# A change to a kernel

A Trainium2 kernel in raw Bass. Each change is traced through the code before it is run; then its result is given, and at the end why.

## The inputs

From the reference program:

~~~python
D_MODEL = 1024
BATCH = 1
SEQ = 256
DEPTH = 2
NORM_EPS = 1e-6
GLA_HEADS = 4
GLA_DV = D_MODEL // 8
GLA_DK = GLA_DV // 2
GLA_LOWRANK = 16
GLA_TAU = 16.0
GLA_CHUNK = 64
NSA_HEADS = 8
NSA_KV_GROUPS = 2
NSA_HEAD_DIM = D_MODEL // 16
CMP_BLOCK = 32
CMP_STRIDE = 16
CMP_HIDDEN = 4 * NSA_HEAD_DIM
SEL_BLOCK = 64
N_SELECT = 8
WINDOW = 512
Q_BLOCK = 128
D_INNER = 2 * D_MODEL
SSM_HEAD_DIM = 64
SSM_HEADS = D_INNER // SSM_HEAD_DIM
SSM_GROUPS = 4
SSM_STATE = 128
CONV_K = 4
SSM_CHUNK = 64
CONV_CH = D_INNER + 2 * SSM_GROUPS * SSM_STATE
FFN_DENSE = ((8 * D_MODEL // 3 + 127) // 128) * 128
N_EXPERTS = 8
TOP_K = 2
FFN_EXPERT = 7 * D_MODEL // 2
N_EVEN = (DEPTH + 1) // 2
N_ODD = DEPTH // 2
HYB_SPLITS = (GLA_HEADS * GLA_DK, GLA_HEADS * GLA_DK, GLA_HEADS * GLA_DV, GLA_LOWRANK, GLA_HEADS * GLA_DV,
              NSA_HEADS * NSA_HEAD_DIM, 6 * NSA_KV_GROUPS * NSA_HEAD_DIM, 3 * NSA_HEADS)
HYB_IN = sum(HYB_SPLITS)
SSM_SPLITS = (D_INNER, CONV_CH, SSM_HEADS)
def setup_inputs(seed=0):
    out = dict(first_inputs(seed))
    for name, value in second_inputs(seed + 1).items():
        if name != "x":
            out[name + "_2"] = value
    return out
def setup_inputs(seed=0):
    import zlib
    import numpy as np
    out = dict(_drawn_inputs(seed))
    spreads = {}
    factors = {'gla_gk_bias': 5.297,
     'nsa_cmp_pe': 4.675,
     'ssm_conv_b': 4.262,
     'ssm_d': 2.986,
     'pre_norm_gain_2': 2.835,
     'post_norm_gain_2': 3.711,
     'b_ada_2': 2.973}
    for name, (base, spread) in spreads.items():
        noise = np.random.default_rng([zlib.crc32(name.encode()), seed]).standard_normal(out[name].shape)
        drawn = base * np.exp(spread * noise) if base else spread * noise
        out[name] = __import__('jax').numpy.asarray(drawn.astype(out[name].dtype))
    for name, factor in factors.items():
        out[name] = (out[name] * factor).astype(out[name].dtype)
    return out
~~~

## The kernel

This version passes the check below. Parts that the changes do not touch are left out, as marked.

~~~python
import math
from collections import namedtuple
from contextlib import ExitStack, nullcontext
import numpy as np
import concourse.bass as bass
from concourse import mybir
F32 = mybir.dt.float32
F32R = mybir.dt.float32r
I32 = mybir.dt.int32
U32 = mybir.dt.uint32
ALU = mybir.AluOpType
ACT = mybir.ActivationFunctionType
AX = mybir.AxisListType
D = 1024
T = 256
NT = 2
KD = 8
# ... lines 18 to 22 left out
QUARTER = 1024
# ... lines 24 to 60 left out
    def tick(self, sem, name, by=1):
        n = self.reached.get(sem.name, 0) + by
        self.reached[sem.name] = n
        self.brought[name] = (sem, n)
        return sem, by
    def when(self, name):
        return (None, 1) if self.known is None else self.known[name]
# ... lines 68 to 77 left out
class Banks:
    def __init__(self, k, turn=range(8), freed=None):
        self.k, self.turn, self.freed = k, list(turn), {} if freed is None else freed
    def only(self, *turn):
        return Banks(self.k, turn, self.freed)
# ... lines 83 to 90 left out
    def hand(self, pe, b, name, freed):
        for event in self.freed.get(b, ()):
            pe.wait_ge(*self.k.when(event))
        self.freed[b] = freed
        self.k.bank_of[name] = b
        return self.k.banks[b]
    def hold_first(self, n):
        held, self.turn = self.turn[:n], self.turn[n:]
# ... lines 99 to 124 left out
    def get(self, *shape):
        n = int(np.prod(shape))
        assert self.at + n <= ARENA, (self.at, n)
        ap = self.arena[:, self.at:self.at + n]
        self.at += n
        if len(shape) == 2:
            ap = ap.rearrange("p (a b) -> p a b", b=shape[1])
        elif len(shape) == 3:
            ap = ap.rearrange("p (a b c) -> p a b c", b=shape[1], c=shape[2])
        return ap
# ... lines 135 to 137 left out
        self.S = Semaphores(*(ctx.enter_context(nc.semaphore(n)) for n in SEMAPHORES))
        self.ledger = Ledger()
        self.tick, self.when = self.ledger.tick, self.ledger.when
# ... lines 141 to 147 left out
        self.X = sb("X", [128, NT, D])
# ... lines 149 to 156 left out
        self.macc = sb("macc", [128, 3 * D])
        self.mods = sb("mods", [128, 6, 24])
        self.st = sb("st", [128, 64])
# ... lines 160 to 162 left out
        self.banks = [ctx.enter_context(nc.psum_tensor(f"ps{i}", [128, 512], F32)) for i in range(8)]
# ... lines 164 to 166 left out
        self.C = {n: self.cst[:, a:a + w] for n, (a, w) in CL.items()}
        self.caus_spare = self.C["caus"][:, 128:256]
        self.V = {n: self.par[:, a:a + w] for n, (a, w) in PL.items()}
# ... lines 170 to 176 left out
        self.bank_of = {}
# ... lines 178 to 182 left out
        self.norm_space = NormSpace(self.arena)
        A = Space(self.arena, self.norm_space.end + 2048)
        self.final_space = A.get(4, 512)
        self.stream = Stream(self)
        self.landed = [self.S.raw_landed0, self.S.raw_landed1, self.S.raw_landed2, self.S.raw_landed3, self.S.raw_landed4, self.S.raw_landed5]
    def start_over(self):
        self.banks_turn = Banks(self)
# ... lines 190 to 196 left out
        self.xn = A.get(NT, D)
# ... lines 198 to 209 left out
        self.va, self.ra = A.get(NT, 512), A.get(NT, 512)
        self.qb = A.get(4, T)
# ... lines 212 to 275 left out
        self.xn = A.get(NT, D)
# ... lines 277 to 283 left out
        after = A.at
# ... lines 285 to 306 left out
        self.qk = A.get(2, NT * 512)
# ... lines 308 to 314 left out
HYB_ITEMS = (("kv", 512), ("qb", 512), ("rest", 296), ("qk", 512), ("va", 512), ("ra", 512))
class Stream:
    def __init__(self, k):
        d = k.d
        self.halves, self.first, self.chunks, self.chunk_of = [], {}, [], {}
        self.back = []
        for i in range(6):
# ... lines 322 to 328 stand in the diff
        self.at = {}
        at = 0
        for name, n in HYB_ITEMS:
            self.at["hyb", name] = len(self.halves)
# ... lines 333 to 360 left out
    def add(self, name, src, width=QUARTER):
# ... lines 362 to 368 left out
    def ask(self, key, src, width, freed):
        if key not in self.chunk_of:
            self.chunk_of[key] = len(self.chunks)
            self.chunks.append((src, width, freed))
def landed(k, key):
    c = k.stream.chunk_of[key]
    return k.landed[c % RING], 16 * (c // RING + 1), k.ring[c % RING]
def on_sync(sp, k):
    S, d = k.S, k.d
    sp.dma_start(k.par[:, :], d["par"]).then_inc(S.params_landed, 16)
    sp.dma_start(k.X[:, :, :], d["x"].rearrange("(t p) n -> p t n", p=128)).then_inc(S.x_landed, 16)
    for c, (src, width, freed) in enumerate(k.stream.chunks):
# ... lines 381 to 396 left out
def split_scalar(a, k, upto):
    while k.at_half["scalar"] <= min(upto, len(k.stream.halves) - 1):
        m = k.at_half["scalar"]
        k.at_half["scalar"] += 1
        w = k.stream.halves[m][1]
        sem, value, raw = landed(k, ("half", m))
        a.wait_ge(sem, value)
        if m >= SPLITS:
            a.wait_ge(k.S.half_used, m - SPLITS + 1)
        a.activation(k.high[m % SPLITS][:, 0:w], raw[:, 0:w], ACT.Copy).then_inc(k.S.half_rounded, 1)
def split_vector(v, k, upto):
    while k.at_half["vector"] <= min(upto, len(k.stream.halves) - 1):
        m = k.at_half["vector"]
        k.at_half["vector"] += 1
        src, w = k.stream.halves[m]
        k.stream.ask(("half", m), src, w, f"half{m}")
        _, _, raw = landed(k, ("half", m))
        v.wait_ge(k.S.half_rounded, m + 1)
        v.tensor_tensor(k.low[m % SPLITS][:, 0:w], raw[:, 0:w], k.high[m % SPLITS][:, 0:w], ALU.subtract).then_inc(*k.tick(k.S.half_split, f"half{m}"))
def half(pe, k, m):
# ... lines 417 to 423 left out
def mm(pe, out, a, b, start=True, stop=True):
    return pe.matmul(out, a, b, start=start, stop=stop, skip_group_check=True)
def turn(pe, k, out, in_, n=128):
    return pe.transpose(out, in_, k.C["ident"][0:n, 0:n])
# ... lines 428 to 451 stand in the diff
        if n == 0:
            v.wait_ge(*when("c.silu" if i == 0 else f"mod{i - 1}.sum" if kind == "step" else f"mod{i - 1}.gates"))
            v.tensor_scalar(m, w[:, :], c, None, ALU.mult).then_inc(*tick(S.mod_stepped, f"mod{i}.step{r}"))
        else:
            v.wait_ge(*when(f"mod{i}.step{before}"))
            v.scalar_tensor_tensor(out=m, in0=w[:, :], scalar=c, in1=m, op0=ALU.mult, op1=ALU.add).then_inc(*tick(S.mod_stepped, f"mod{i}.step{r}"))
# ... lines 458 to 468 stand in the diff
        v.scalar_tensor_tensor(out=m, in0=m, scalar=1.0, in1=k.V[f"n{i}"], op0=ALU.add, op1=ALU.mult).then_inc(*tick(S.mod_ready, f"mod{i}.ready"))
    else:
        bank = k.banks[k.bank_of.get(f"mod{i}.gates", 0)]
        m = k.mods[:, i, 16:24]
        v.wait_ge(*when(f"mod{i}.gates"))
        v.tensor_tensor(m, bank[:, 16:24], bias[:, 16:24], ALU.add).then_inc(*tick(S.mod_ready, f"mod{i}.{'gated' if i < 4 else 'biased'}"))
        if i >= 4:
            v.wait_ge(*when(f"mod{i}.biased"))
            v.tensor_tensor(m, m, k.V[f"post{i - 4}"], ALU.mult).then_inc(*tick(S.mod_ready, f"mod{i}.gated"))
def back_tensor(pe, k):
    if k.at_back["tensor"] == len(k.stream.back):
# ... lines 480 to 491 stand in the diff
    pe.wait_ge(*k.when(steps))
# ... lines 493 to 518 stand in the diff
        if limit is None or k.at_back[name] < k.stream.back.index(limit):
            step(e, k)
def dense_back(e, k, name, part):
    back_steps(e, k, name, (0, 2, 1, 1)[part], BACK_PAUSE)
def back_until(e, k, name, i, kind):
    step = back_tensor if name == "tensor" else back_vector
    while k.at_back[name] <= k.stream.back.index((kind, i, 0)):
        step(e, k)
def newton_vector(v, k, name, y, v2, t0):
    S, tick, when = k.S, k.tick, k.when
# ... lines 529 to 542 left out
def fill(pe, k, banks, n):
    bank = banks.borrow(pe, "fill")
    for _ in range(n):
# ... lines 546 to 556 stand in the diff
        norm_turn_tensor(pe, k, i, t, banks)
        if 1 <= i <= 3 and t == 0:
# ... lines 559 to 571 stand in the diff
        bank = banks.take(pe, f"n{i}.{t}.{h}", f"n{i}.full{t}.{h}")
        for j in range(4):
            c = 4 * h + j
            last = turn(pe, k, bank[:, j * 128:(j + 1) * 128], k.norm_space.xn[:, t, c * 128:(c + 1) * 128])
        last.then_inc(*k.tick(k.S.norm_turned, f"n{i}.turn{t}.{h}"))
# ... lines 577 to 586 stand in the diff
        return
    if i == 5:
# ... lines 589 to 600 left out
    for t, h in ((1, 0), (0, 1), (1, 1)) if i == 1 else ((0, 1), (1, 0), (1, 1)) if 2 <= i <= 3 else ((1, 0), (1, 1)):
        norm_round_scalar(a, k, i, t, h)
# ... lines 603 to 609 stand in the diff
        c = 4 * h + j
        a.activation(k.norm_space.fulls[2 * t + h][:, j, :], bank[:, j * 128:(j + 1) * 128], ACT.Identity, bias=k.mods[:, i, c:c + 1],
                     scale=k.mods[:, i, 8 + c:9 + c]).then_inc(*k.tick(k.S.norm_filled_a, f"n{i}.full{t}.{h}"))
def norm_round_scalar(a, k, i, t, h):
    a.wait_ge(*k.when(f"n{i}.full{t}.{h}"))
    a.activation(k.hH[:, 4 * h:4 * h + 4, t * 128:(t + 1) * 128], k.norm_space.fulls[2 * t + h],
                 ACT.Copy).then_inc(*k.tick(k.S.h_rounded, f"n{i}.high{t}.{h}"))
def first_norm_vector(v, k):
    S, tick, when = k.S, k.tick, k.when
    squares = k.st[:, 56:60].rearrange("p (t c) -> p t c", c=2)
    v2, y, t0 = (k.st[:, n:n + 2] for n in (34, 36, 38))
    v.wait_ge(*when("x.squared3"))
    v.tensor_tensor(v2.unsqueeze(2), squares[:, :, 0:1], squares[:, :, 1:2], ALU.add).then_inc(*tick(S.vector_step, "n0.a"))
    v.wait_ge(*when("n0.a"))
    v.tensor_scalar(v2, v2, 1.0 / D, EPS, ALU.mult, ALU.add).then_inc(*tick(S.vector_step, "n0.mean"))
    newton_vector(v, k, "n0", y, v2, t0)
# ... lines 626 to 633 stand in the diff
        norm_newton_vector(v, k, 5, 1)
        for h in range(2):
            norm_low_vector(v, k, 5, 0, h)
        norm_scale_vector(v, k, 5, 1)
        split_vector(v, k, k.stream.first["second_out0"] + 5 + SPLITS)
        norm_fill_vector(v, k, 5, 1)
        for h in range(2):
# ... lines 641 to 660 stand in the diff
        for t, h in ((1, 0), (0, 1), (1, 1)) if i == 1 else ((0, 1), (1, 0), (1, 1)):
            norm_low_vector(v, k, i, t, h)
        return
    norm_fill_vector(v, k, 4, 0)
    newton_vector(v, k, "n4.1", k.st[:, 43:44], k.st[:, 41:42], k.st[:, 45:46])
# ... lines 666 to 675 left out
def norm_mean_vector(v, k, i, t, before):
    S, tick, when = k.S, k.tick, k.when
    v2 = k.st[:, 34 + t:35 + t]
    v.wait_ge(*when(f"{before}.squared{2 * t + 1}"))
    v.tensor_tensor(v2, k.st[:, 56 + 2 * t:57 + 2 * t], k.st[:, 57 + 2 * t:58 + 2 * t], ALU.add).then_inc(*tick(S.vector_step, f"n{i}.{t}.a"))
# ... lines 681 to 689 left out
    bank = k.banks[k.bank_of.get(f"n{i}.{t}.{h}", 0)]
# ... lines 691 to 707 left out
        bank = k.banks_turn.take(pe, f"{name}.{c}", f"{name}.copied{c}")
# ... lines 709 to 714 left out
        bank = k.banks[k.bank_of.get(f"{name}.{c}", 0)]
# ... lines 716 to 721 left out
        bank = banks.take(pe, f"{name}.gate.{c}", f"{name}.gate.copied{c}")
# ... lines 723 to 757 left out
def add_vector(v, k, name, done, gate, ready, tmp, i):
    for event in ready:
        v.wait_ge(*k.when(event))
    for t in range(NT):
# ... lines 762 to 766 left out
        for c in range(2):
            n, s = 2 * t + c, slice(c * 512, (c + 1) * 512)
            v.wait_ge(*k.when(f"{name}.gated{n}"))
            v.tensor_tensor(k.X[:, t, s], k.X[:, t, s], tmp[:, n, :], ALU.add).then_inc(*k.tick(k.S.added, f"{name}.added{n}"))
# ... lines 771 to 773 left out
def roots_scalar(a, k):
    a.activation(k.st[:, 60:61], k.C["ones"][:, 0:1], ACT.Sqrt).then_inc(*k.tick(k.S.scalar_step, "roots"))
def squares_scalar(a, k, name, done=0, i=0):
    if done:
        roots_scalar(a, k)
    for t in range(NT):
# ... lines 780 to 785 left out
        if t == 0 and done:
            split_scalar(a, k, done - 1 - 2 + SPLITS)
            norm_fill_scalar(a, k, i, 0)
            norm_round_scalar(a, k, i, 0, 0)
# ... lines 790 to 800 stand in the diff
        m = k.stream.at["hyb", name]
# ... lines 802 to 807 stand in the diff
            for n in range(4 if name in FEATURES else 2):
                b = n // 2 if name in FEATURES else n
                if b not in outs:
                    outs[b] = items.take(pe, f"{name}.{b}", *item_freed(name, b))
                for kk in range(2):
# ... lines 813 to 816 left out
                    else:
                        last = mm3(pe, outs[n][:, 0:width], [x[:, c, n * 128:(n + 1) * 128] for x in (k.hH, k.hL)], [x[:, kk, :] for x in w],
# ... lines 819 to 825 stand in the diff
            pe.wait_ge(S.start_landed, 64)
            live.append(hybrid_attend_tensor(pe, k, pairs))
        elif name == "rest":
            live.append(gla_tensor(pe, k, linear, one))
    while live:
        advance(live)
        back_steps(pe, k, "tensor", 2, ("gates", 1, 0))
# ... lines 833 to 847 left out
def hybrid_scalar(a, k):
    norm_scalar(a, k, 0)
    split_scalar(a, k, SPLITS - 1)
    live = []
    for name, _ in HYB_ITEMS:
        m = k.stream.at["hyb", name]
        for q in range(4):
# ... lines 855 to 862 stand in the diff
            a.wait_ge(k.S.start_landed, 64)
            live.append(hybrid_attend_scalar(a, k))
        elif name == "rest":
# ... lines 866 to 868 left out
    a.activation(k.dtw3[:, :, 0:32], k.dtw[:, :, :], ACT.Copy).then_inc(*k.tick(k.S.small_split, "dtw.high"))
    a.activation(k.row3[:, :, 0:8], k.router, ACT.Copy).then_inc(*k.tick(k.S.small_split, "row3.high"))
    split_scalar(a, k, k.stream.first["hyb_out"] + 3 + SPLITS)
    squares_scalar(a, k, "hyb", k.stream.first["hyb_out"] + 8, 1)
def item_scalar(a, k, name, banks):
    S, tick, Y = k.S, k.tick, k.Y
    if name == "kv":
        for g in range(2):
            a.activation(Y.vc2[0:64, g, :], banks[1][64 * g:64 * g + 64, 0:256], ACT.Copy).then_inc(*tick(S.proj_out_a, "kv.moved1"))
            a.activation(Y.vc2[64:128, g, 0:255], banks[1][64 * g:64 * g + 64, 1:256], ACT.Copy).then_inc(*tick(S.proj_out_a, "kv.moved1"))
        for g in range(2):
            a.activation(Y.keys[64 * g:64 * g + 64, 1, g, :], banks[1][64 * g:64 * g + 64, 256:512], ACT.Copy).then_inc(*tick(S.proj_out_a, "kv.moved1"))
# ... lines 881 to 886 left out
    elif name == "qk":
        a.activation(Y.ka, banks[1][:, :].rearrange("p (a n) -> p a n", a=2), ACT.Copy).then_inc(*tick(S.proj_out_a, "qk.moved1"))
    elif name == "va":
        a.activation(Y.va[:, 1, :], banks[1][:, :], ACT.Copy).then_inc(*tick(S.proj_out_a, "va.moved1"))
    else:
        for t in range(NT):
            a.activation(Y.ra[:, t, :], banks[t][:, :], ACT.Silu).then_inc(*tick(S.proj_out_a, f"ra.moved{t}"))
def hybrid_vector(v, k):
# ... lines 895 to 900 left out
    split_vector(v, k, SPLITS - 1)
    live = []
    for name, _ in HYB_ITEMS:
        m = k.stream.at["hyb", name]
        for q in range(4):
# ... lines 906 to 914 stand in the diff
            v.wait_ge(k.S.start_landed, 64)
            live.append(hybrid_attend_vector(v, k))
        elif name == "rest":
            live.append(gla_vector(v, k))
    while live:
        advance(live)
        back_steps(v, k, "vector", 2, ("gates", 1, 0))
# ... lines 922 to 930 left out
    S, tick, when, Y = k.S, k.tick, k.when, k.Y
# ... lines 932 to 952 left out
        bank = banks.take(pe, f"{name}.mix{c}", f"{name}.low{c}")
# ... lines 954 to 962 left out
        bank = k.banks[k.bank_of.get(f"{name}.mix{c}", 0)]
# ... lines 964 to 968 left out
        bank = k.banks[k.bank_of.get(f"{name}.mix{c}", 0)]
# ... lines 970 to 977 left out
    S, tick, when, Y = k.S, k.tick, k.when, k.Y
    bank = banks.take(pe, "gla.lr", "gla.lrT")
    for t in range(NT):
        pe.wait_ge(*when(f"rest.lr{t}"))
        last = turn(pe, k, bank[0:16, t * 128:(t + 1) * 128], Y.lr[:, t, :])
    last.then_inc(*tick(S.gla_tensor, "gla.lr"))
    yield
    bank = banks.take(pe, "gla.z", "gla.z")
    pe.wait_ge(*when("gla.lrT"))
    for j in range(2):
        last = mm(pe, bank[:, j * 256:(j + 1) * 256], k.gkup[:, j * 128:(j + 1) * 128], Y.lrT[0:16, :])
# ... lines 989 to 991 left out
    bank = banks.take(pe, "gla.ke", "gla.kem")
# ... lines 993 to 1000 left out
        bank = banks.take(pe, f"gla.att{t}", f"gla.bounded{t}")
# ... lines 1002 to 1014 left out
        bank = banks.take(pe, f"gla.state{t}", f"gla.kept{t + 1}")
# ... lines 1016 to 1025 left out
        bank = banks.take(pe, f"gla.out{t}", f"gla.squared{4 * t + 3}")
# ... lines 1027 to 1044 left out
def gla_scalar(a, k):
    S, tick, when, Y = k.S, k.tick, k.when, k.Y
# ... lines 1047 to 1049 left out
    a.activation(lf, lf, ACT.Exp, scale=-1.0).then_inc(*tick(S.gla_scalar, "gla.exp"))
    a.wait_ge(*when("gla.exp"))
    a.activation(lf, lf, ACT.Ln, bias=1.0).then_inc(*tick(S.gla_scalar, "gla.ln"))
# ... lines 1053 to 1055 left out
    for n in range(4):
        s = slice(64 * n, 64 * n + 64)
        for j in range(2):
            a.activation(Y.ke[:, j, s], Y.z[:, j, s], ACT.Exp, bias=Y.z[:, j, 64 * n + 63:64 * n + 64],
                         scale=-1.0).then_inc(*tick(S.gla_scalar, "gla.toend"))
    a.activation(Y.eb, Y.z, ACT.Exp).then_inc(*tick(S.gla_scalar, "gla.eb"))
    a.activation(lf, zf, ACT.Exp, scale=-1.0).then_inc(*tick(S.gla_scalar, "gla.down"))
# ... lines 1063 to 1070 left out
        bank = k.banks[k.bank_of.get(f"gla.out{t}", 0)]
# ... lines 1072 to 1083 left out
def gla_vector(v, k):
    S, tick, when, Y = k.S, k.tick, k.when, k.Y
# ... lines 1086 to 1090 left out
    bank = k.banks[k.bank_of.get("gla.z", 0)]
# ... lines 1092 to 1118 left out
        bank = k.banks[k.bank_of.get(f"gla.att{t}", 0)]
# ... lines 1120 to 1128 left out
    for t in range(NT):
        bank = k.banks[k.bank_of.get(f"gla.state{t}", 0)]
        v.wait_ge(*when(f"gla.stated{t}"))
        for n in (2 * t, 2 * t + 1)[0:2 - t]:
            src = bank[:, 256 * (n % 2):256 * (n % 2) + 256].rearrange("p (a b) -> p a b", a=2)
# ... lines 1134 to 1163 left out
def compressed_tensor(pe, k, banks):
    S, tick, when, Y = k.S, k.tick, k.when, k.Y
    yield
    flat = banks.take(pe, "cmp.flat", "cmp.flat")
    for j in range(2):
        pe.wait_ge(*when(f"cmp.win{j}"))
        for q in range(4):
            sem, value, w = landed(k, ("cmp", j, q))
# ... lines 1172 to 1177 left out
    bank = banks.take(pe, "cmp.hid", "cmp.hid")
    for c in range(4):
        last = mm(pe, bank[:, 32 * c:32 * c + 30], Y.flat_h[:, 128 * c:128 * c + 128], k.caus_spare[:, 0:30])
# ... lines 1181 to 1183 left out
    bank = banks.take(pe, "cmp.kv", "cmp.kcT", "cmp.vcm")
# ... lines 1185 to 1189 left out
        last = mm(pe, bank[0:120, 64:128], Y.four[:, h, :], k.cmp2[:, 1, h, :], h == 0, h == 1)
    last.then_inc(*tick(S.cmp_tensor, "cmp.valued"))
    yield
    bank = banks.take(pe, "cmp.s", "cmp.biased")
# ... lines 1194 to 1202 left out
    bank = banks.take(pe, "cmp.p", "cmp.moved")
    pe.wait_ge(*when("cmp.kept"))
    for t in range(NT):
        last = turn(pe, k, bank[0:120, t * 128:(t + 1) * 128], Y.pc[:, t, :])
# ... lines 1207 to 1210 left out
        bank = banks.take(pe, f"cmp.o{t}", f"cmp.done{t}")
# ... lines 1212 to 1218 left out
    S, tick, when, Y = k.S, k.tick, k.when, k.Y
# ... lines 1220 to 1225 left out
    a.activation(Y.htm, Y.htm, ACT.Exp, scale=-2.0 * math.sqrt(2.0 / math.pi)).then_inc(*tick(S.cmp_scalar, "cmp.exp"))
# ... lines 1227 to 1240 left out
    S, tick, when, Y = k.S, k.tick, k.when, k.Y
# ... lines 1242 to 1259 left out
    bank = k.banks[k.bank_of.get("cmp.hid", 0)]
# ... lines 1261 to 1281 left out
    bank = k.banks[k.bank_of.get("cmp.kv", 0)]
# ... lines 1283 to 1327 left out
def attend_tensor(pe, k, name, A, branches, pairs, qT, kT, val, banks, held):
    S, tick, when = k.S, k.tick, k.when
# ... lines 1330 to 1359 left out
def attend_scalar(a, k, name, A, branches, pairs, before=None):
    S, tick, when = k.S, k.tick, k.when
# ... lines 1362 to 1383 left out
def attend_vector(v, k, name, A, branches, pairs, table, slope, finish, before=None):
    S, tick, when = k.S, k.tick, k.when
# ... lines 1386 to 1416 left out
NSA_PAIRS = ((0, 4), (1, 5), (2, 6), (3, 7))
def hybrid_attend_tensor(pe, k, banks):
    Y, when = k.Y, k.when
# ... lines 1420 to 1422 left out
    steps = attend_tensor(pe, k, "nsa", Y.attend, 2, NSA_PAIRS, lambda g: Y.qb[:, g, :], lambda b, g: Y.keys[:, b, :, :],
# ... lines 1424 to 1434 left out
    S, tick, when, Y = k.S, k.tick, k.when, k.Y
# ... lines 1436 to 1451 left out
    S, tick, when = k.S, k.tick, k.when
# ... lines 1453 to 1497 left out
    S, tick, when = k.S, k.tick, k.when
# ... lines 1499 to 1501 left out
        bank = k.banks[k.bank_of.get(f"up{j}.{q}", 0)]
# ... lines 1503 to 1513 left out
    S, tick, when = k.S, k.tick, k.when
    for q in range(2):
        n = 2 * j + q
        bank = k.banks[k.bank_of.get(f"up{j}.{q}", 0)]
# ... lines 1518 to 1583 left out
def mamba_tensor(pe, k):
    S, tick, when, M = k.S, k.tick, k.when, k.M
    halves, beside = k.banks_turn.only(0, 1, 2, 3), k.banks_turn.only(4, 5, 6, 7)
# ... lines 1587 to 1592 left out
    live = [time_tensor(pe, k, beside), gate_tensor(pe, k, "ssm", 2, beside)]
# ... lines 1594 to 1633 left out
def mamba_scalar(a, k):
    S, tick, when, M = k.S, k.tick, k.when, k.M
    norm_scalar(a, k, 2)
    live = [time_scalar(a, k), gate_scalar(a, k, "ssm", M.gate)]
    advance(live)
    for j in SSM_ORDER:
        m = k.stream.at["ssm", j]
        for q in range(4):
            if q == 3 and j < 4:
                z_scalar(a, k, j)
# ... lines 1644 to 1659 stand in the diff
    squares_scalar(a, k, "ssm", m + 16, 3)
def mamba_vector(v, k):
    S, tick, when, M = k.S, k.tick, k.when, k.M
# ... lines 1663 to 1665 left out
    back_until(v, k, "vector", 2, "gates")
    live = [time_vector(v, k)]
    advance(live)
# ... lines 1669 to 1676 stand in the diff
                live.append(scan_vector(v, k))
        if j >= 4:
            live.append(conv_vector(v, k, j))
# ... lines 1680 to 1687 stand in the diff
    add_vector(v, k, "ssm", m + 16, M.gate, ("ssm.gate.copied4",), M.tmp, 3)
def time_tensor(pe, k, banks):
    S, tick, when, M = k.S, k.tick, k.when, k.M
    bank = banks.take(pe, "dt", "dt.in")
# ... lines 1692 to 1700 left out
    bank = banks.take(pe, "cum", "dt.toend")
# ... lines 1702 to 1704 left out
    mm(pe, bank[:, 64:96], k.C["ones"], M.a[:, 0, :]).then_inc(*tick(S.dt_tensor, "dt.cum"))
# ... lines 1706 to 1767 left out
def conv_scalar(a, k, j):
# ... lines 1769 to 1772 left out
    for q, (f, n) in enumerate(conv_features(j)):
# ... lines 1774 to 1779 left out
        a.activation(conv_slot(k, f), bank, ACT.Identity, bias=k.V["convb"][:, f:f + 1],
                     scale=cw[:, f, 3:4]).then_inc(*tick(S.conv_in, f"ssm{j}.moved{q // 2}"))
# ... lines 1782 to 1860 left out
def scan_scalar(a, k):
    S, tick, when, M = k.S, k.tick, k.when, k.M
    for s in range(SCAN_STEPS):
# ... lines 1864 to 1879 left out
        if g is not None and r >= 2:
# ... lines 1881 to 1884 left out
            for j in range(2):
                f = 2 * (r - 2) + j
                a.activation(M.y[g][0][:, f, :], bank[:, j * 256:(j + 1) * 256], ACT.Copy,
                             scale=k.V["gnorm"][:, 4 * g + f:4 * g + f + 1]).then_inc(*tick(S.ssd_rounded, f"y{g}.high{r - 2}"))
# ... lines 1889 to 2017 left out
def moe_scalar(a, k):
# ... lines 2019 to 2028 left out
    for q in range(n_items + 2):
# ... lines 2030 to 2050 left out
        if q == NI:
            a.wait_ge(*when("route.flag"))
            value = a.value_load(k.flag[0:1, 0:1], min_val=0, max_val=2 * T)
    over_scalar(a, k, value)
    roots_scalar(a, k)
def moe_vector(v, k):
# ... lines 2057 to 2069 left out
    for q in range(n_items + 2):
# ... lines 2071 to 2096 left out
        if q == NI:
            v.wait_ge(*when("route.flag"))
            value = v.value_load(k.flag[0:1, 0:1], min_val=0, max_val=2 * T)
# ... lines 2100 to 2216 left out
def gather_scalar(a, k, e):
# ... lines 2218 to 2220 left out
    for q in range(2):
# ... lines 2222 to 2226 left out
        for j in range(4):
            c = 4 * q + j
            a.activation(E.fulls[q][:, j, :], bank[:, j * CAP:(j + 1) * CAP], ACT.Identity, bias=k.mods[:, 3, c:c + 1],
                         scale=k.mods[:, 3, 8 + c:9 + c]).then_inc(*tick(S.gather_filled, f"hg{e}.full{q}"))
# ... lines 2231 to 2332 left out
def over_sync(sp, k):
    S, E, d = k.S, k.E, k.d
    sp.wait_ge(*k.when(f"sc{N_EXP - 1}.1.added1"))
    value = sp.value_load(k.flag[0:1, 0:1], min_val=0, max_val=2 * T)
# ... lines 2337 to 2352 left out
def over_tensor(pe, k):
    S, tick, when, E = k.S, k.tick, k.when, k.E
    value = pe.value_load(k.flag[0:1, 0:1], min_val=0, max_val=2 * T)
# ... lines 2356 to 2522 left out
def second_tensor(pe, k, l):
    S, tick, when, N = k.S, k.tick, k.when, k.N
    halves, beside = k.banks_turn.only(0, 1, 2, 3), k.banks_turn.only(6, 7)
# ... lines 2526 to 2604 left out
def second_scalar(a, k, l):
# ... lines 2606 to 2610 left out
    for part in range(2):
        name = f"s{l}.{part}"
# ... lines 2613 to 2620 stand in the diff
                if part == 1:
                    a.wait_ge(*when(f"s{l}.0.turned{i}.2" if i < 2 else f"s{l}.0.valued7"))
                a.activation(dst[:, 1, :], k.banks[k.bank_of.get(f"{name}.{i}.1", 0)][:, :], ACT.Copy).then_inc(*tick(S.proj_out_a, f"{name}.moved{i}.1"))
# ... lines 2624 to 2629 left out
                live.append(gate_scalar(a, k, f"s{l}", N.gate))
            if i == 1:
# ... lines 2632 to 2639 stand in the diff
    roots_scalar(a, k)
    for t in range(NT):
        rows_done(a, k, f"s{l}", t, m + 8)
        for n in (2 * t, 2 * t + 1):
            a.activation(N.g[:, n % 2, :], k.banks[k.bank_of.get(f"s{l}.out{n}", 0)][:, :], ACT.Square,
                         accum_out=k.st[:, 32 + 8 * t + n % 2:33 + 8 * t + n % 2]).then_inc(*tick(S.scalar_step, f"s{l}.ysquared{n}"))
        root_scalar(a, k, f"s{l}.{t}", k.st[:, 35 + 8 * t:36 + 8 * t], k.st[:, 34 + 8 * t:35 + 8 * t])
# ... lines 2647 to 2656 left out
def second_attend_scalar(a, k, l, part):
# ... lines 2658 to 2662 left out
    for j in range(2):
        a.activation(N.kz[64 * j:64 * j + 64, 2:4, j, :], bv[64 * j:64 * j + 64, :, :], ACT.Copy).then_inc(*tick(S.proj_out_a, f"{name}.T1.2"))
    yield
    yield from attend_scalar(a, k, name, N.attend, 1, SECOND_PAIRS, f"s{l}.0" if part else None)
    for c in (4 * part, 4 * part + 2):
        a.wait_ge(*when(f"s{l}.turned{c}"))
        a.activation(k.rT[0][:, c:c + 2, :], k.banks[k.bank_of.get(f"s{l}.mix{c}", 0)][:, :].rearrange("p (a b) -> p a b", a=2),
                     ACT.Copy).then_inc(*tick(S.mix_rounded, f"s{l}.high{c}"))
        yield
def second_vector(v, k, l):
# ... lines 2673 to 2679 left out
    for part in range(2):
        name = f"s{l}.{part}"
# ... lines 2682 to 2689 stand in the diff
                back_until(v, k, "vector", 4 + l, "gates")
            if i < 3:
# ... lines 2692 to 2697 left out
                second_rope_vector(v, k, l, part, i)
            if i == 1:
# ... lines 2700 to 2707 stand in the diff
    v.wait_ge(*when(f"s{l}.gate.copied4"))
# ... lines 2709 to 2904 left out
def layout(i):
    g = {k: np.asarray(v) for k, v in i.items()}
# ... lines 2907 to 2909 left out
    mod_w = [g["hyb_mod_w"][0], g["dense_mod_w"][0], g["ssm_mod_w"][0], g["moe_mod_w"][0], g["w_ada_2"][0], g["w_ada_2"][1]]
# ... lines 2911 to 2917 stand in the diff
    cols += [fm(g["post_norm_gain_2"][0]), fm(g["post_norm_gain_2"][1]), fm(g["final_norm"]), fm(g["gla_out_norm"][0])]
    cols.append(fm(g["gla_gk_bias"][0]))
    cols.append(g["ssm_conv_w"][0].T.reshape(24, 128, 4).transpose(1, 0, 2).reshape(128, 96))
    cols += [fm(g["ssm_conv_b"][0]), fm(g["ssm_gate_norm"][0])]
    cols.append(g["nsa_cmp_pe"][0].reshape(2, 16, 128).transpose(2, 0, 1).reshape(128, 32))
    a["par"] = np.concatenate(cols, 1)
# ... lines 2924 to 2934 left out
    q, k, v, lr, r, qb, kv, gb = np.split(w, [256, 512, 1024, 1040, 1552, 2064, 2832], axis=1)
    qb = qb.reshape(D, 2, 4, 64).transpose(0, 2, 1, 3).reshape(D, 512)
# ... lines 2937 to 2967 left out
~~~

## The check

Each version is built for the chip and then run in the instruction-level simulator with its race detector on. The run must end, and the outputs must be finite and agree with the reference within bounds. A version can fail by a data race, a semaphore race, a deadlock, NaN or inf, wrong values, a read of memory that it has not written, or a refusal by the build. The simulator fills memory that was never written with NaN and refuses most reads of bytes that still belong to an earlier tile.

## Change 1, to the kernel above

~~~diff
--- before.py
+++ after.py
@@ -322,7 +322,7 @@
             steps, gates = [("step", i, r) for r in range(2 * KD)], [("gate", i, 2 * KD + r) for r in range(KD)]
             late = [("rest", i, r) for r in range(3)] if i == 4 else gates[0:3]
             if i == 0:
-                self.back += steps[0::2] + [("shift", 0, 0)] + steps[1::2] + [("sum", 0, 0)] + gates
+                self.back += gates
                 continue
             self.back += steps[0:3] + [("gates", i - 1, 0)] + steps[3:] + late + [("sum", i, 0)] + [g for g in gates if g not in late]
         self.back += [("rest", 5, 0), ("rest", 5, 1), ("gates", 5, 0)]
@@ -428,24 +428,20 @@
 def mod_col(i):
     return 16 + (8 if i >= 4 else 0)
 BACK_PAUSE = ("gate", 4, 2 * KD)
-DIRECT = (10, 9)
+DIRECT = (2, 5, 8, 9, 15)
 def back_vector(v, k):
     if k.at_back["vector"] == len(k.stream.back):
         return
     kind, i, r = k.stream.back[k.at_back["vector"]]
     k.at_back["vector"] += 1
-    if kind in ("rest", "shift"):
+    if kind == "rest":
         return
     S, tick, when = k.S, k.tick, k.when
     mod, bias = k.d["mod"][i], k.V[f"b{i}"]
     if kind in ("step", "gate"):
         k.stream.ask(("mod", i, r), mod[r], QUARTER, f"mod{i}.step{r}")
-        if i == 0 and r in DIRECT:
-            return
         sem, value, w = landed(k, ("mod", i, r))
         n, part, before = (r // 2, r % 2, r - 2) if kind == "step" else (r - 2 * KD, 2, r - 1)
-        if i == 0 and before in DIRECT:
-            before -= 2
         c = k.st[:, mod_col(i) + n:mod_col(i) + n + 1]
         m = k.macc[:, part * D:(part + 1) * D]
         v.wait_ge(sem, value)
@@ -458,11 +454,6 @@
     elif kind == "sum":
         bank = k.banks[k.bank_of.get(f"mod{i}.sum", 0)]
         m = k.mods[:, i, 8:16]
-        if i == 0:
-            v.wait_ge(*when(f"mod0.step{DIRECT[-1]}"))
-            v.tensor_tensor(k.mods[:, 0, 0:16], k.banks[k.bank_of.get("mod0.direct", 0)][:, 0:16], bias[:, 0:16], ALU.add).then_inc(*tick(S.mod_ready, "mod0.biased"))
-            v.wait_ge(*when("mod0.biased"))
-            bias = k.mods[:, 0, :]
         v.wait_ge(*when(f"mod{i}.sum"))
         v.tensor_tensor(k.mods[:, i, 0:16], bank[:, 0:16], bias[:, 0:16], ALU.add).then_inc(*tick(S.mod_ready, f"mod{i}.summed"))
         v.wait_ge(*when(f"mod{i}.summed"))
@@ -480,12 +471,7 @@
         return
     kind, i, r = k.stream.back[k.at_back["tensor"]]
     k.at_back["tensor"] += 1
-    if i == 0 and kind == "step" and r in DIRECT:
-        direct_tensor(pe, k, r)
     if kind in ("step", "gate", "rest"):
-        return
-    if i == 0 and kind in ("shift", "sum"):
-        first_sum_tensor(pe, k, kind)
         return
     lo, hi, steps = (0, 16, f"mod{i}.step15") if kind == "sum" else (16, 24, f"mod{i}.step23")
     bank = k.back_banks.borrow(pe, f"mod{i}.{kind}" if kind == "sum" else f"mod{i}.gates", f"mod{i}.summed" if kind == "sum" else f"mod{i}.gated")
@@ -493,26 +479,85 @@
     for j in range(lo, hi):
         last = mm(pe, bank[:, j:j + 128], k.macc[:, j * 128:(j + 1) * 128], k.C["ones"])
     last.then_inc(*k.tick(k.S.mod_summed, f"mod{i}.sum" if kind == "sum" else f"mod{i}.gates"))
+def first_ask(k):
+    order = [("mod", 0, r) for r in range(KD)] + [("half", 0), ("half", 1)] + [("mod", 0, r) for r in range(KD, 2 * KD)]
+    for key in order:
+        if key[0] == "half":
+            src, w = k.stream.halves[key[1]]
+            k.stream.ask(key, src, w, f"half{key[1]}")
+        else:
+            k.stream.ask(key, k.d["mod"][0][key[2]], QUARTER, f"mod0.step{key[2]}")
+def first_step_vector(v, k, r):
+    if r in DIRECT:
+        return
+    n, h = r % KD, r // KD
+    c, m = k.st[:, 16 + n:17 + n], k.macc[:, h * D:(h + 1) * D]
+    sem, value, w = landed(k, ("mod", 0, r))
+    v.wait_ge(sem, value)
+    before = [x for x in range(h * KD, r) if x not in DIRECT]
+    if before:
+        v.wait_ge(*k.when(f"mod0.step{before[-1]}"))
+        v.scalar_tensor_tensor(out=m, in0=w[:, :], scalar=c, in1=m, op0=ALU.mult, op1=ALU.add).then_inc(*k.tick(k.S.mod_stepped, f"mod0.step{r}"))
+    else:
+        v.wait_ge(*k.when("c.silu"))
+        v.tensor_scalar(m, w[:, :], c, None, ALU.mult).then_inc(*k.tick(k.S.mod_stepped, f"mod0.step{r}"))
+def first_columns(ap, h):
+    return ap[:, 0:16].rearrange("p (a b) -> p a b", a=2)[:, :, 4 * h:4 * h + 4]
+def first_ready_vector(v, k, h):
+    S, tick, when = k.S, k.tick, k.when
+    m = k.mods[:, 0, 8 + 4 * h:12 + 4 * h]
+    v.wait_ge(*when(f"mod0.step{[r for r in DIRECT if r // KD == h][-1]}"))
+    v.tensor_tensor(first_columns(k.mods[:, 0, :], h), first_columns(k.banks[k.bank_of.get("mod0.direct", 0)], h), first_columns(k.V["b0"], h),
+                    ALU.add).then_inc(*tick(S.mod_ready, f"mod0.biased{h}"))
+    v.wait_ge(*when(f"mod0.biased{h}"))
+    v.wait_ge(*when("mod0.sum" if h else "mod0.sum0"))
+    v.tensor_tensor(first_columns(k.mods[:, 0, :], h), first_columns(k.banks[k.bank_of.get(f"mod0.sum{h}", 0)], h), first_columns(k.mods[:, 0, :], h),
+                    ALU.add).then_inc(*tick(S.mod_ready, f"mod0.summed{h}"))
+    v.wait_ge(*when(f"mod0.summed{h}"))
+    v.scalar_tensor_tensor(out=m, in0=m, scalar=1.0, in1=k.V["n0"][:, 4 * h:4 * h + 4], op0=ALU.add, op1=ALU.mult).then_inc(*tick(S.mod_ready, f"mod0.ready{h}"))
+    v.wait_ge(*when(f"mod0.ready{h}"))
 def direct_tensor(pe, k, r):
-    n, part = r // 2, r % 2
+    n, h = r % KD, r // KD
     if r == DIRECT[0]:
-        k.banks_turn.hand(pe, 1, "mod0.direct", ("mod0.biased",))
+        k.banks_turn.hand(pe, 3, "mod0.direct", ("mod0.biased0", "mod0.biased1"))
+        pe.wait_ge(*k.when("c.silu"))
     bank = k.banks[k.bank_of["mod0.direct"]]
     sem, value, w = landed(k, ("mod", 0, r))
-    pe.wait_ge(*k.when("c.silu"))
     pe.wait_ge(sem, value)
-    same = [x for x in DIRECT if x % 2 == part]
+    same = [x for x in DIRECT if x // KD == h]
     for j in range(8):
-        last = mm(pe, bank[:, 8 * part + j:8 * part + j + 1], w[:, j * 128:(j + 1) * 128], k.st[:, 16 + n:17 + n], r == DIRECT[0] and j == 0, r == same[-1])
+        col = 8 * (j // 4) + 4 * h + j % 4
+        last = mm(pe, bank[:, col:col + 1], w[:, j * 128:(j + 1) * 128], k.st[:, 16 + n:17 + n], r == DIRECT[0] and j == 0, r == same[-1])
     last.then_inc(*k.tick(k.S.mod_summed, f"mod0.step{r}"))
-def first_sum_tensor(pe, k, kind):
-    if kind == "shift":
-        k.banks_turn.hand(pe, 2, "mod0.sum", ("mod0.summed",))
-    bank = k.banks[k.bank_of["mod0.sum"]]
-    pe.wait_ge(*k.when("mod0.step14" if kind == "shift" else "mod0.step15"))
-    for j in range(*((0, 8) if kind == "shift" else (8, 16))):
-        last = mm(pe, bank[:, j:j + 128], k.macc[:, j * 128:(j + 1) * 128], k.C["ones"])
-    last.then_inc(*k.tick(k.S.mod_summed, "mod0.shift" if kind == "shift" else "mod0.sum"))
+def first_sum_tensor(pe, k, h):
+    k.banks_turn.hand(pe, 2, f"mod0.sum{h}", (f"mod0.summed{h}",))
+    bank = k.banks[k.bank_of[f"mod0.sum{h}"]]
+    pe.wait_ge(*k.when(f"mod0.step{[r for r in range(h * KD, (h + 1) * KD) if r not in DIRECT][-1]}"))
+    for j in range(8):
+        col = 8 * (j // 4) + 4 * h + j % 4
+        last = mm(pe, bank[:, col:col + 128], k.macc[:, h * D + j * 128:h * D + (j + 1) * 128], k.C["ones"])
+    last.then_inc(*k.tick(k.S.mod_summed, "mod0.sum" if h else "mod0.sum0"))
+def first_turn_tensor(pe, k, h):
+    for t in range(NT):
+        pe.wait_ge(*k.when(f"n0.x{t}.{h}"))
+        bank = k.banks_turn.hand(pe, 4 + 2 * t + h, f"n0.{t}.{h}", (f"n0.full{t}.{h}",))
+        for j in range(4):
+            c = 4 * h + j
+            last = turn(pe, k, bank[:, j * 128:(j + 1) * 128], k.norm_space.xn[:, t, c * 128:(c + 1) * 128])
+        last.then_inc(*k.tick(k.S.norm_turned, f"n0.turn{t}.{h}"))
+def first_norm_tensor(pe, k):
+    direct_tensor(pe, k, 2)
+    direct_tensor(pe, k, 5)
+    pe.wait_ge(k.S.tables_landed, 16)
+    first_turn_tensor(pe, k, 0)
+    first_sum_tensor(pe, k, 0)
+    direct_tensor(pe, k, 8)
+    first_turn_tensor(pe, k, 1)
+    direct_tensor(pe, k, 9)
+def first_rest_tensor(pe, k):
+    direct_tensor(pe, k, 15)
+    first_sum_tensor(pe, k, 1)
+    fill(pe, k, k.banks_turn.only(2), 5)
 def back_steps(e, k, name, n, limit=None):
     step = back_tensor if name == "tensor" else back_vector
     for _ in range(n):
@@ -546,11 +591,7 @@
         mm(pe, bank[:, :], k.C["ident"], k.cst[:, 0:512])
 NORM_FILL = (0, 6, 6, 6, 4, 3)
 def norm_tensor(pe, k, i, banks):
-    if i > 0:
-        back_until(pe, k, "tensor", i, "sum")
-    else:
-        back_steps(pe, k, "tensor", 8)
-        pe.wait_ge(k.S.tables_landed, 16)
+    back_until(pe, k, "tensor", i, "sum")
     if i > 3:
         fill(pe, k, banks, NORM_FILL[i])
     for t in range(NT - 1 if i > 3 else NT):
@@ -559,13 +600,6 @@
             fill(pe, k, banks, NORM_FILL[i])
     if i > 3:
         fill(pe, k, banks, 6 if i == 5 else 3)
-    if i == 0:
-        back_steps(pe, k, "tensor", 5)
-        fill(pe, k, k.banks_turn, 1)
-        back_steps(pe, k, "tensor", 1)
-        fill(pe, k, k.banks_turn, 4)
-        back_until(pe, k, "tensor", 0, "sum")
-        fill(pe, k, k.banks_turn, 4)
 def norm_turn_tensor(pe, k, i, t, banks):
     pe.wait_ge(*k.when(f"n{i}.x{t}"))
     for h in range(2):
@@ -577,10 +611,11 @@
 def norm_scalar(a, k, i):
     if i == 0:
         first_norm_scalar(a, k)
-        split_scalar(a, k, 1)
+        split_scalar(a, k, 0)
         norm_fill_scalar(a, k, 0, 0, 0)
         for t in range(NT):
             norm_round_scalar(a, k, 0, t, 0)
+        split_scalar(a, k, 2)
         norm_fill_scalar(a, k, 0, 1, 1)
         for t in (1, 0):
             norm_round_scalar(a, k, 0, t, 1)
@@ -603,7 +638,7 @@
 def norm_root_scalar(a, k, i, t):
     root_scalar(a, k, f"n{i}.{t}", k.st[:, 38 + t:39 + t], k.st[:, 34 + t:35 + t])
 def norm_fill_scalar(a, k, i, t, h=0):
-    a.wait_ge(*k.when(f"mod{i}.ready"))
+    a.wait_ge(*k.when(f"mod{i}.ready" if i > 0 else f"mod0.ready{h}"))
     bank = k.banks[k.bank_of.get(f"n{i}.{t}.{h}", 0)]
     a.wait_ge(*k.when(f"n{i}.turn{t}.{h}"))
     for j in range(4):
@@ -626,8 +661,10 @@
 def first_norm_scalar(a, k):
     root_scalar(a, k, "n0", k.st[:, 38:40], k.st[:, 34:36])
     a.wait_ge(*k.when("n0.y"))
-    for t in range(NT):
-        a.activation(k.norm_space.xn[:, t, :], k.X[:, t, :], ACT.Copy, scale=k.st[:, 36 + t:37 + t]).then_inc(*k.tick(k.S.x_scaled, f"n0.x{t}"))
+    for h in range(2):
+        for t in range(NT):
+            a.activation(k.norm_space.xn[:, t, h * 512:(h + 1) * 512], k.X[:, t, h * 512:(h + 1) * 512], ACT.Copy,
+                         scale=k.st[:, 36 + t:37 + t]).then_inc(*k.tick(k.S.x_scaled, f"n0.x{t}.{h}"))
 def norm_vector(v, k, i, before):
     if i == 5:
         norm_mean_vector(v, k, 5, 1, before)
@@ -641,20 +678,28 @@
             norm_low_vector(v, k, 5, 1, h)
         return
     if i == 0:
-        back_steps(v, k, "vector", 4)
+        first_ask(k)
+        for r in range(5):
+            first_step_vector(v, k, r)
         first_norm_vector(v, k)
-    back_until(v, k, "vector", i, "sum")
-    v.wait_ge(*k.when(f"mod{i}.ready"))
-    if i == 0:
+        for r in range(5, KD):
+            first_step_vector(v, k, r)
+        first_ready_vector(v, k, 0)
         norm_fill_vector(v, k, 0, 1, 0)
         split_vector(v, k, 0)
         for t in range(NT):
             norm_low_vector(v, k, 0, t, 0)
+        split_vector(v, k, 1)
+        for r in range(KD, 2 * KD):
+            first_step_vector(v, k, r)
+        split_vector(v, k, 2)
+        first_ready_vector(v, k, 1)
         norm_fill_vector(v, k, 0, 0, 1)
-        split_vector(v, k, 1)
         for t in (1, 0):
             norm_low_vector(v, k, 0, t, 1)
         return
+    back_until(v, k, "vector", i, "sum")
+    v.wait_ge(*k.when(f"mod{i}.ready"))
     if 1 <= i <= 3:
         for t in range(NT):
             norm_fill_vector(v, k, i, t)
@@ -790,11 +835,12 @@
 def advance(live):
     live[:] = [track for track in live if next(track, track) is not track]
 FEATURES = ("kv", "qb", "qk")
-HYB_BACK = {"kv": 1, "qb": 1, "rest": 1, "qk": 1, "va": 1, "ra": 1}
+def hybrid_back(name, q):
+    return 0 if name == "kv" and q < 2 else 1
 def hybrid_tensor(pe, k):
     S, when = k.S, k.when
-    norm_tensor(pe, k, 0, k.banks_turn.only(4, 5, 6, 7))
-    items, linear, pairs, one = (k.banks_turn.only(*n) for n in ((0, 1, 2), (3,), (5, 6), (7,)))
+    first_norm_tensor(pe, k)
+    items, linear, pairs, one = (k.banks_turn.only(*n) for n in ((0, 1, 2, 4, 0, 1, 2, 0, 1, 2, 0, 1), (3,), (5, 6), (7,)))
     k.back_banks = linear
     live = []
     for name, width in HYB_ITEMS:
@@ -802,6 +848,8 @@
         outs = {}
         for q in range(4):
             if name == "kv" and q % 2 == 0:
+                if q == 2:
+                    first_rest_tensor(pe, k)
                 for t in range(NT):
                     pe.wait_ge(*when(f"n0.low{t}.{q // 2}"))
             w = [x.rearrange("p (k n) -> p k n", k=2) for x in half(pe, k, m + q)]
@@ -819,7 +867,7 @@
                                    c == 0, c == 7)
             last.then_inc(S.half_used, 1)
             advance(live)
-            back_steps(pe, k, "tensor", HYB_BACK[name])
+            back_steps(pe, k, "tensor", hybrid_back(name, q))
         if name == "kv":
             live.append(compressed_tensor(pe, k, one))
         elif name == "qb":
@@ -855,8 +903,8 @@
             if q == 3:
                 a.wait_ge(k.S.half_used, m + 4)
                 item_scalar(a, k, name, [k.banks[k.bank_of.get(f"{name}.{n}", 0)] for n in range(2)])
+            advance(live)
             split_scalar(a, k, m + q + SPLITS)
-            advance(live)
         if name == "kv":
             live.append(compressed_scalar(a, k))
         elif name == "qb":
@@ -906,9 +954,9 @@
             if q == 3:
                 v.wait_ge(k.S.half_used, m + 4)
                 item_vector(v, k, name, [k.banks[k.bank_of.get(f"{name}.{n}", 0)] for n in range(2)])
+            advance(live)
             split_vector(v, k, m + q + SPLITS)
-            advance(live)
-            back_steps(v, k, "vector", HYB_BACK[name])
+            back_steps(v, k, "vector", hybrid_back(name, q))
         if name == "kv":
             live.append(compressed_vector(v, k))
         elif name == "qb":
@@ -1644,16 +1692,16 @@
             elif q == 3:
                 item = conv_scalar(a, k, j)
                 next(item)
+            advance(live)
             split_scalar(a, k, m + q + SPLITS)
-            advance(live)
             if scan_starts(j, q):
                 live.append(scan_scalar(a, k))
         if j >= 4:
             live.append(item)
     m = k.stream.first["ssm_out"]
     for c in range(12):
+        advance(live)
         split_scalar(a, k, m + c + SPLITS)
-        advance(live)
         advance(live)
     while live:
         advance(live)
@@ -1669,8 +1717,8 @@
     for j in SSM_ORDER:
         m = k.stream.at["ssm", j]
         for q in range(4):
+            advance(live)
             split_vector(v, k, m + q + SPLITS)
-            advance(live)
             if j in SSM_ORDER[0:4]:
                 back_steps(v, k, "vector", 1, BACK_PAUSE)
             if scan_starts(j, q):
@@ -1680,8 +1728,8 @@
             advance(live[-1:])
     m = k.stream.first["ssm_out"]
     for c in range(12):
+        advance(live)
         split_vector(v, k, m + c + SPLITS)
-        advance(live)
         advance(live)
     while live:
         advance(live)
@@ -2613,8 +2661,8 @@
         for i in range(4):
             m = k.stream.at[f"second{l}", 8 * l + 4 * part + i]
             for q in range(4):
+                advance(live)
                 split_scalar(a, k, m + q + SPLITS)
-                advance(live)
             a.wait_ge(S.half_used, m + 4)
             if i < 3:
                 dst = N.v if i == 2 else N.qkv[i]
@@ -2632,8 +2680,8 @@
                 live.append(second_attend_scalar(a, k, l, part))
     m = k.stream.first[f"second_out{l}"]
     for c in range(4):
+        advance(live)
         split_scalar(a, k, m + c + SPLITS)
-        advance(live)
         advance(live)
     while live:
         advance(live)
@@ -2682,8 +2730,8 @@
         for i in range(4):
             m = k.stream.at[f"second{l}", 8 * l + 4 * part + i]
             for q in range(4):
+                advance(live)
                 split_vector(v, k, m + q + SPLITS)
-                advance(live)
                 if part + i > 0:
                     back_steps(v, k, "vector", 1)
             if part == 1 and i == 0:
@@ -2700,8 +2748,8 @@
                 live.append(second_attend_vector(v, k, l, part))
     m = k.stream.first[f"second_out{l}"]
     for c in range(4):
+        advance(live)
         split_vector(v, k, m + c + SPLITS)
-        advance(live)
         advance(live)
     while live:
         advance(live)
@@ -2911,7 +2959,9 @@
     mod_b = [g["hyb_mod_b"][0], g["dense_mod_b"][0], g["ssm_mod_b"][0], g["moe_mod_b"][0], g["b_ada_2"][0], g["b_ada_2"][1]]
     norms = [g["hyb_norm"][0], g["dense_norm"][0], g["ssm_norm"][0], g["moe_norm"][0], g["pre_norm_gain_2"][0],
              g["pre_norm_gain_2"][1]]
-    for j in range(6):
+    w = mod_w[0].reshape(8, 128, 3, 2, 512)
+    a["mod0"] = np.concatenate([w[:, :, 0:2].transpose(3, 0, 1, 2, 4).reshape(16, 128, QUARTER), w[:, :, 2].reshape(8, 128, QUARTER)])
+    for j in range(1, 6):
         w = mod_w[j].reshape(8, 128, 3, D).transpose(1, 0, 2, 3)
         a[f"mod{j}"] = in_pieces(np.concatenate([w[:, :, 0:2].reshape(128, -1), w[:, :, 2].reshape(128, -1)], 1)[None], 24)[0]
     cols = [fm(g["c"][0]), fm(g["c_2"][0])] + [fm(b) for b in mod_b] + [fm(n) for n in norms]
~~~

### Trace

1. The hunks in order.
- Stream: the step, shift and sum entries of mod 0 leave `self.back`; the gates stay.
- `DIRECT` goes from (10, 9) to (2, 5, 8, 9, 15), and `back_vector` loses its mod-0 cases.
- New functions `first_ask`, `first_step_vector`, `first_ready_vector`. `direct_tensor` moves from bank 1 to bank 3, `first_sum_tensor` runs once per half h in bank 2, and the turns use banks 4 to 7.
- Norm 0: scalar scaling of xn per half, waits on `mod0.ready{h}`, new places for the splits.
- `items` gets a 12-entry bank order, and `hybrid_back` gives 0 for kv q<2.
- `advance` moves before `split_*` in many loops.
- `layout`: `mod0` gets a half-major order.

2. Layout. `reshape(8, 128, 3, 2, 512)` has axes n, p, part, h, column. After `transpose(3, 0, 1, 2, 4)`, piece r = 8h+n holds 512 shift columns and then 512 scale columns of half h. Chunk j of 128 is therefore part j//4, feature block 4h + j%4. The code writes `col = 8 * (j // 4) + 4 * h + j % 4`, which matches. The 8 gate pieces keep n order. The shape is 24 x 128 x 1024.

3. Accumulation on vector. Half 0 runs r = 0 (`tensor_scalar`), then 1, 3, 4, 6, 7. Half 1 skips 8 and 9, so at r=10 `before` is empty and it initialises `macc[:, D:2D]`; then 11 to 14 follow. Direct takes n = 2, 5 and n = 0, 1, 7. Every n occurs once per half. `first_sum_tensor` waits on step7 and on step14, the last non-direct steps.

4. The overlapping sums. Each matmul writes 128 columns from `col` with start=True. For h=0 the columns run 0,1,2,3,8,9,10,11. Does a later write spoil an earlier answer? The columns ascend, so each starts above the earlier answers. For h=1 they are 4..7, 12..15, also ascending. `first_columns` reads exactly those. Garbage at 4..7 in the h=0 pass is not read.

5. `has_written` in bank 3. Only r=2, j=0 has start. By the Trainium skill's PSUM page it clears the bits of the bank; later columns overwrite at their first write and add afterwards. r=8 first writes columns 4..7 and 12..15 with clear bits, and 9 and 15 then add. No other group enters bank 3 before `mod0.biased1`: the linear track and back bank go through the `freed` tuple ("mod0.biased0", "mod0.biased1").

6. Is the vector read of bank 3 ordered with the tensor writes? `first_ready_vector(0)` waits for `mod0.step5` and reads columns 0..3 and 8..11. The tensor queue is direct 2, direct 5, turns, `first_sum_tensor(0)`, `direct_tensor(8)`. Direct 8 waits only for its landed chunk, not for `mod0.biased0`. So the bytes are disjoint (h=1 columns are 4..7 and 12..15), but both touch one bank in every quadrant with no semaphore between them. The PSUM page asks for a guard by bank × quadrant. In time, the vector engine reads soon after its own step7, while the tensor engine after the same step7 first performs eight 128-column fp32 matmuls into bank 2. The two accesses would not meet in the modelled time, though nothing but timing separates them. This stays open as a hazard: a checker that goes by unordered banks would report it; one that goes by bytes or actual overlap would not.

7. Bank 2. `mod0.sum1` is handed only after `mod0.summed0`. The fill on bank 2 borrows after that; whether it waits for `mod0.summed1` is in the left-out `borrow`. `qb.0` takes bank 2 afterwards on the same tensor queue.

8. Chunk order. `first_ask` gives chunks 0..7 = mod 0..7, 8 = half0, 9 = half1, 10..17 = mod 8..15; half2 is 18. With six landed semaphores (ring of 6), chunk 8 needs direct 2, chunk 11 needs direct 5, chunk 14 needs half0, chunk 15 needs half1, chunk 16 needs direct 8, chunk 17 needs direct 9, chunk 18 needs step10. Does vector block before freeing these? It splits half0, then half1, then does steps 10..14, and only then waits for half2. Scalar rounds half0, fills and rounds, then half1 and half2. Half2 lands once step10 and the tensor's 8 and 9 are done. No cycle.

9. The tensor side of the same path. kv q=0 and q=1 need the low parts of h=0 and halves 0 and 1, which vector finishes before step 10. Then `first_rest_tensor` runs direct 15 (chunk 17) and sum 1 (step14). Vector's `first_ready_vector(1)` waits for both. If half2 must wait for one used half, q=0 supplies it. The fill needs nothing later than summed1. No cycle.

10. Turns. Scalar writes xn in the order (h, t) and ticks `n0.x{t}.{h}`; `first_turn_tensor` waits for exactly that slice. Banks 4, 5, 6, 7 go to (t,h) = (0,0), (0,1), (1,0), (1,1). Scalar fills (0,0) and (1,1), vector (1,0) and (0,1), so each bank has one reader. Scalar waits on `mod0.ready{h}`, and vector waits on the same events at the end of `first_ready_vector`. The h=1 writes to mods touch other columns than the h=0 fills read.

11. Items. Twelve entries serve six items of two banks: kv 0,1; qb 2,4; rest 0,1; qk 2,0; va 1,2; ra 0,1. Bank 4 was last used by `n0.0.0`, freed by `n0.full0.0`, through the shared `freed`. Pairs (5,6), linear 3 and one 7 do not overlap it.

12. Macc reuse. Mod 1's first step waits on `mod{i - 1}.sum`, the name kept for h=1; the h=0 sum precedes it on the tensor queue, and matmuls complete in program order by the Trainium skill's TensorE page. Gates of mod 0 start from `c.silu` into part 2.

13. `advance` before `split`. Could a track wait for a tensor result that needs the postponed split? The tensor stage q needs half m+q, while the postponed one is m+q+SPLITS, so it is already split. In vector, side chunks may now be asked earlier than that half, and `landed` looks up by key. The track bodies are partly left out, but no printed cycle appears.

14. Weighing. The arithmetic, names, ring order and bank handovers close. The riskiest access is `direct_tensor(8)` into bank 3 beside the vector read for `mod0.biased0`. Its columns are disjoint, and the eight matmuls of `first_sum_tensor(0)` stand between them in time, but no wait does. If anything fails first, it is this bank conflict. The forecast leans to a pass, with that reserve.

Verdict before the run: it passes the check (chance of passing: 62 in 100).

### Result

The version failed with a data race.

~~~text
PsumBankConflict: PSUM bank conflict (core 0): PE WRITE(ps3) and the earlier DVE READ(ps3) both use PSUM bank 3, partitions 0-31, and nothing orders them: the earlier instruction is DVE instruction #21 and engine PE is only synchronized with DVE instructions through #20.
Prior Instruction I-16874 : DVE TensorTensor wait:S[mod_summed]>=2 out=[dt.float32@mods_set:[[144, 128], [8, 2], [1, 4]]] in=[dt.float32@ps3_set:[[512, 128], [8, 2], [1, 4]], dt.float32@par_set+16:[[403, 128], [8, 2], [1, 4]]] op=AluOpType.add  update:S[mod_ready]++1
Current Instruction I-93 :  PE Matmult wait:S[raw_landed4]>=32 out=[dt.float32@ps3_set+4:[[512, 128], [1, 1]]] in=[dt.float32@st_set+16:[[64, 128], [1, 1]], dt.float32@ring4_set:[[1024, 128], [1, 128]]] start_tensor_calc=False stop_tensor_calc=False tile_size=(128, 128) tile_position=(0, 0) 
~~~

## Trying a fix

Step 6 found this fault. DVE instruction #21 is the `mod0.biased0` add, which reads `ps3` after `mod_summed` >= 2; I-93 is `direct_tensor(8)` writing `ps3` from column 4, synchronized only through #20. The first h=1 matmul must wait for `mod0.biased0`.

~~~diff
--- before.py
+++ after.py
@@ -526,4 +526,6 @@
     pe.wait_ge(sem, value)
     same = [x for x in DIRECT if x // KD == h]
+    if h == 1 and r == same[0]:
+        pe.wait_ge(*k.when("mod0.biased0"))
     for j in range(8):
         col = 8 * (j // 4) + 4 * h + j % 4
~~~

Direct 8 now follows the bank 3 read, and 9 and 15 follow direct 8 in queue order. The awaited add needs only direct 5 and vector work before it, none of which needs direct 8, so no cycle arises. Chunk 16 is requested behind direct 8 and is needed only at step 14. Bank 2 already waits for `mod0.summed0`. The remaining risk is a second fault in the reordered `advance` calls or the left-out `borrow`. Chance of passing: 82 in 100.

The patched version passed the check.

The pass confirms that waiting for `mod0.biased0` before direct 8 closes the reported conflict and makes no deadlock; it says nothing of a chip, where the patched version was not run. The patch cures the fault. The one order it adds puts direct 8, and what follows it in the tensor queue, after that read; `first_sum_tensor(0)` ahead of it already waits for `mod0.step7`. Bank 2 needs no such mend: each half is handed under its own `mod0.summed{h}`.

## Why change 1 failed

The deciding rule is in the message and in the Trainium skill's PSUM page: guard by bank × quadrant, not address. Before the change both direct groups were written ahead of the only read, which waited on `DIRECT[-1]`. On a chip, a real overlap raises `PSUM_COLLISION` and can return wrong data; whether these two would meet there was not tried, and only timing separates them.

The trace in hindsight. Step 6 found the pair and the bank × quadrant rule, then left it open because the two accesses "would not meet in the modelled time". It assumed that the checker might go by bytes or by actual overlap. The check runs with a race detector, and the rule concerns ordering: on the tensor queue up to the first matmul of direct 8, the printed waits reach `c.silu`, `tables_landed`, scalar events, `mod0.step7` and landed chunks, none of them later on vector than the read. `mod0.step7` is issued before `first_ready_vector(v, k, 0)`, so it cannot order it. That was enough to forecast a failure by a race.

Step 14 repeated the error by ranking an unordered pair as a reserve. Step 5 holds for the `has_written` bits, but it does not settle step 6: the `freed` tuple concerns later users of bank 3, not the second half of the same handover.

To carry over. When one PSUM bank is filled in two parts in the same quadrants and another engine reads the first part between them, look for a wait that orders the second part's first matmul after that read, on the read's own event or on one that follows it; disjoint columns and elapsed time do not replace it.
